# A change to a kernel

A Trainium2 kernel in raw Bass. Each change is traced through the code before it is run; then its result is given, and at the end why.

## The inputs

From the reference program:

~~~python
D_MODEL = 1024
BATCH = 1
SEQ = 512
DEPTH = 2
DEC_BATCH = 8
DEC_SEQ = 4
PAST_LEN = 4096
PAGE_SIZE = 128
HEAD_SIZE = 64
N_HEADS = D_MODEL // HEAD_SIZE
D_RWKV = N_HEADS * HEAD_SIZE
D_CONV = D_MODEL // 2
CONV_WIDTH = 31
LORA_DECAY = 64
LORA_ICLR = 64
LORA_GATE = 128
D_FF = 2816
SHIFT_W = 3 * D_RWKV + LORA_DECAY + LORA_ICLR + LORA_GATE
IN_W = SHIFT_W + 2 * D_CONV + 2 * D_MODEL
NORM_EPS = 1e-6
GN_EPS = 64e-5
LN_EPS = 1e-5
kernel_name = "rwkv7_conformer_conv_gated_hybrid_step"
_drawn_inputs = setup_inputs
def setup_inputs(seed: int = 0) -> dict:
    key = jax.random.key(seed)
    ks = iter(jax.random.split(key, 40))
    nrm = lambda shape, s: jax.random.normal(next(ks), shape, jnp.float32) * s
    gain = lambda shape: 1.0 + nrm(shape, 0.02)
    L, D, F, DA, DC = DEPTH, D_MODEL, D_FF, D_RWKV, D_CONV
    w0_base = jnp.linspace(-6.0, -1.0, DA, dtype=jnp.float32)
    return {
        'x_prompt': nrm((BATCH, SEQ, D), 1.0),
        'x_sample': nrm((DEC_BATCH, DEC_SEQ, D), 1.0),
        'state_wkv': nrm((L, DEC_BATCH, N_HEADS, HEAD_SIZE, HEAD_SIZE), 0.3),
        'state_shift': nrm((L, DEC_BATCH, D), 1.0),
        'state_conv': nrm((L, DEC_BATCH, CONV_WIDTH - 1, DC), 0.5),
        'ffn1_norm': gain((L, D)),
        'ffn1_w_gate': nrm((L, D, F), D ** -0.5),
        'ffn1_w_up': nrm((L, D, F), D ** -0.5),
        'ffn1_w_down': nrm((L, F, D), F ** -0.5),
        'mix_norm': gain((L, D)),
        'w_in': nrm((L, D, IN_W), D ** -0.5),
        'mu': jax.random.uniform(next(ks), (L, SHIFT_W), jnp.float32),
        'w0': w0_base[None, :] + nrm((L, DA), 0.1),
        'w_decay_up': nrm((L, LORA_DECAY, DA), 0.5 * LORA_DECAY ** -0.5),
        'a0': nrm((L, DA), 0.1),
        'w_iclr_up': nrm((L, LORA_ICLR, DA), 0.5 * LORA_ICLR ** -0.5),
        'w_gate_up': nrm((L, LORA_GATE, DA), LORA_GATE ** -0.5),
        'k_k': 0.85 + nrm((L, DA), 0.02),
        'k_a': gain((L, DA)),
        'r_k': nrm((L, N_HEADS, HEAD_SIZE), 0.1),
        'ln_x_g': gain((L, DA)),
        'ln_x_b': nrm((L, DA), 0.02),
        'conv_w': nrm((L, CONV_WIDTH, DC), CONV_WIDTH ** -0.5),
        'conv_b': nrm((L, DC), 0.02),
        'conv_ln_g': gain((L, DC)),
        'conv_ln_b': nrm((L, DC), 0.02),
        'w_conv_out': nrm((L, DC, D), DC ** -0.5),
        'w_out': nrm((L, D, D), D ** -0.5),
        'ffn2_norm': gain((L, D)),
        'ffn2_w_gate': nrm((L, D, F), D ** -0.5),
        'ffn2_w_up': nrm((L, D, F), D ** -0.5),
        'ffn2_w_down': nrm((L, F, D), F ** -0.5),
        'final_norm': gain((D,)),
    }
def setup_inputs(seed=0):
    import zlib
    import numpy as np
    out = dict(_drawn_inputs(seed))
    spreads = {}
    factors = {'ffn1_norm': 3.51,
     'ln_x_g': 30.956,
     'ln_x_b': 29.409,
     'conv_b': 3.168,
     'conv_ln_g': 20.618,
     'conv_ln_b': 20.585,
     'ffn2_norm': 5.147,
     'final_norm': 7.484,
     'r_k': 2.758}
    for name, (base, spread) in spreads.items():
        noise = np.random.default_rng([zlib.crc32(name.encode()), seed]).standard_normal(out[name].shape)
        drawn = base * np.exp(spread * noise) if base else spread * noise
        out[name] = __import__('jax').numpy.asarray(drawn.astype(out[name].dtype))
    for name, factor in factors.items():
        out[name] = (out[name] * factor).astype(out[name].dtype)
    return out
~~~

## The kernel

This version passes the check below. Parts that the changes do not touch are left out, as marked.

~~~python
from contextlib import ExitStack
import numpy as np
import concourse.bass as bass
# ... lines 4 to 9 stand in the diff
D = 1024
KT = D // 128
TP = 512
NB, NT = 8, 4
TS = NB * NT
T = TP + TS
TH = T + NB
N = 64
NH = D // N
DFF = 2816
FT = DFF // 128
DC = 512
CT = DC // 128
CW = 31
HIST = CW - 1
C = 64
NC = TP // C
PAIRS = NH // 2
LEVELS = 6
# ... lines 29 to 39 left out
Q_FFN1 = 0
Q_LORA = Q_FFN1 + FT
Q_CONV = Q_LORA + 1
Q_PAIR = Q_CONV + CT
Q_LATE = Q_PAIR + 2 * PAIRS
Q_OUT = Q_LATE + KT
Q_FFN2 = Q_OUT + KT // 2
Q_ALL = Q_FFN2 + FT
# ... lines 48 to 51 left out
class Steps:
    def __init__(self, sem, units, names, credit=2):
        self.sem, self.units, self.names, self.credit = sem, units, list(names), credit
    def after(self, l, unit, name):
        n = len(self.names)
        return (l * self.units + unit + self.credit) * n + self.names.index(name) + 1
def build(nc, xt, par, fnorm, shf, cs, s_in, wr, wpa, wpb, wl, wd, consts,
          y_out, wkvp_out, shift_out, convp_out, wkvs_out, convs_out):
    ctx = ExitStack()
    with ctx:
        def sb(name, shape):
            return ctx.enter_context(nc.sbuf_tensor(name, shape, F32))
        def sem(name):
            return ctx.enter_context(nc.semaphore(name))
# ... lines 66 to 73 stand in the diff
        shf_sb = sb("shf_sb", [128, L, KT, NB])
# ... lines 75 to 80 stand in the diff
        mask8 = K[:, K_MASK:K_MASK + 128]
        lev = K[:, K_LEV:K_LEV + LEVELS * C].rearrange("p (l t) -> p l t", l=LEVELS)
        i64 = K[:, K_I64:K_I64 + C]
        scan_keep = K[:, K_SCAN:K_SCAN + TP]
        eps_norm, eps_gn, eps_ln = (K[:, K_EPS + i:K_EPS + i + 1] for i in range(3))
        def P(name, i=0):
            return par_sb[:, bass.ds(COL[name] + i, 1)]
        class Take:
            def __init__(self, start):
                self.at = start
            def __call__(self, *dims):
                n = int(np.prod(dims))
                v = arena[:, self.at:self.at + n]
                self.at += n
                assert self.at <= 36896, self.at
                if len(dims) == 1:
                    return v
                names = "abcd"[:len(dims)]
# ... lines 99 to 107 stand in the diff
        UP = take(CT, HIST + TP)
        US = take(CT, NB, HIST + NT)
        DW = take(CT, T)
        SQT = take(PAIRS, 6, TS)
        SX = take(PAIRS, 3, TS)
        shared = take.at
        Y3 = take(3, TH + 1)
        D3 = take(3, T)
        LW, A, CC, PP, KQ, KK, KP, T1 = (take(T) for _ in range(8))
        GT, GA, GG, BON = take(T), take(T), take(T), take(T)
        PEND = take(NC)
        BK, BKH, ZV, AR, BKT, W = (take(NC, 128) for _ in range(6))
        GM = take(2, NC, 128)
        ML = [take(2, NC, C) for _ in range(2)]
        U, XI, AS = (take(2, NC // 2, C) for _ in range(3))
# ... lines 123 to 125 left out
        take = Take(shared)
        SS, M1, M2 = take(N, N), take(N, N), take(N, N)
        QA, QB = take(D), take(D)
        QT = take(6, NT, N)
        SA, SY, YT = take(N), take(NT, N), take(D)
        YF, YD, YR = take(PAIRS, TS), take(PAIRS, TS), take(PAIRS, TS)
        GB, OB = [take(T) for _ in range(2)], [take(T) for _ in range(2)]
        LQ = [D3[:, 0], D3[:, 1], KK, KP]
        CG = [KK, KP]
        def slots(x):
            return x.rearrange("p (e q) (s t) -> p e (q s) t", q=2, s=2)
        def tokens(x):
            return x[:, 0:TP].rearrange("p (e q t) -> p e q t", q=2, t=C)
        def bank2(s, n):
            return PS[:, 2 * s:2 * s + 2, 0:n]
# ... lines 141 to 147 stand in the diff
        q_put, q_got, y_put, y_got, s_out = (sem(n) for n in ("q_put", "q_got", "y_put", "y_got", "s_out"))
        gemm = Steps(sem("gemm_done"), 2 * Q_ALL, ["tile"], 4)
        xdone = Steps(sem("x_updated"), 3, [f"m{m}" for m in range(KT)], 1)
        norm_a = Steps(sem("norm_act"), 3, [f"sq{k}" for k in range(KT)] + ["rt"])
# ... lines 152 to 157 stand in the diff
        lora_a = Steps(sem("lora_act"), 1, ["y0", "y1", "tanh", "xa", "sg"])
        lora_g = Steps(sem("lora_pool"), 1, [f"d{i}{j}" for i in range(2) for j in range(3)])
        lora_v = Steps(sem("lora_dve"), 1, ["x0", "x1"])
        glu_a = Steps(sem("glu_act"), CT, ["sig"])
        glu_v = Steps(sem("glu_dve"), CT, ["u0", "u1", "us"])
        tap_v = Steps(sem("conv_tap"), CW, [f"{s}{c}" for c in range(CT) for s in "ps"])
        cln_p = Steps(sem("conv_ln_pe"), 1, ["mean", "var"])
        cln_a = Steps(sem("conv_ln_act"), 1, [f"sq{c}" for c in range(CT)] + ["rt"] + [f"out{c}" for c in range(CT)])
        cln_v = Steps(sem("conv_ln_dve"), 1, [f"dc{c}" for c in range(CT)] + ["ri"] + [f"n{c}" for c in range(CT)])
        fp = Steps(sem("front_pe"), PAIRS, ["kk", "dec", "gate", "icl", "g0", "tb", "g1", "tz", "bon"])
        fa = Steps(sem("front_act"), PAIRS, ["y0", "sqk", "rtk", "y1", "lw", "y2", "gt", "a", "p", "ip",
                                             "pw", "zv", "ga", "tb", "tz"])
        fg = Steps(sem("front_pool"), PAIRS, [f"d{i}{j}" for i in range(3) for j in range(3)]
                   + ["s_kk", "s_r", "s_v", "s_kp", "s_b", "s_gt", "s_ga"])
        fv = Steps(sem("front_dve"), PAIRS, ["x0", "inv0", "inv", "kk", "x1", "c", "x2", "t1", "kp", "b",
                                             "bk_b", "bk_k", "pend", "ar_a", "ar_0", "ar_r", "hat", "rk",
                                             "g0", "g1", "bon", "gg"])
        bon_g = Steps(sem("bonus_pool"), PAIRS, ["s"])
        hp = Steps(sem("head_norm_pe"), PAIRS, ["mean", "var"])
        ha = Steps(sem("head_norm_act"), PAIRS, ["sq", "rt"])
        hv = Steps(sem("head_norm_dve"), PAIRS, ["dc", "ri", "gn", "gnb", "ob", "z"])
        bp = Steps(sem("back_pe"), PAIRS, ["x0"] + [f"{s}{i}" for i in range(1, LEVELS) for s in "azt"][:-1]
                   + [f"{s}_{c}" for c in range(NC) for s in ("x", "sa", "s", "y")])
        bg = Steps(sem("back_pool"), PAIRS, [f"ml{i}" for i in range(1, LEVELS)])
        bv = Steps(sem("back_dve"), PAIRS,
                   ["m0l", "m0", "u0"] + [f"{s}{i}" for i in range(1, LEVELS) for s in "ux"][:-1]
                   + [f"{s}_{c}" for c in range(NC) for s in ("sa", "sl", "sh")])
        ba = Steps(sem("back_act"), PAIRS, ["x0"] + [f"a{i}" for i in range(1, LEVELS)]
                   + [f"{s}_{c}" for c in range(NC) for s in ("xs", "y")])
        late_a = Steps(sem("late_act"), KT, ["gb"])
        late_v = Steps(sem("late_dve"), KT, ["ob", "zp", "zs"])
        zero_g = Steps(sem("zeros_pool"), 1, ["y", "up", "zv", "s0"])
        sp_p = Steps(sem("sample_pe"), 1, ["tq0", "tq1", "ty", "mean", "var"])
        sp_a = Steps(sem("sample_act"), 1, ["qa", "qb", "yf", "sq", "rt"])
        SCAN = ["m", "sa", "u", "o", "v", "y", "r"]
        sp_v = Steps(sem("sample_dve"), NT, SCAN)
        sp_g = Steps(sem("sample_pool"), NT, ["sw", "vk"])
# ... lines 195 to 203 stand in the diff
            for s in ALL_STEPS[which]:
                eng.sem_inc(s.sem, len(s.names) * s.credit)
        def alone(eng):
            eng.sem_inc(waits_met, 1)
        def tile_after(l, q, half):
            return gemm.after(l, 2 * q + half, "tile")
# ... lines 210 to 215 stand in the diff
            sp.dma_start(K[:, :], consts).then_inc(const_load, 16)
            sp.dma_start(X[:, :, :], xt).then_inc(x_load, 16)
            sp.dma_start(fn_sb[:, :], fnorm).then_inc(const_load, 16)
# ... lines 219 to 244 stand in the diff
                ffn_loads(l, 0, Q_FFN1, 0)
                load_ring(l, Q_LORA, 0, wr_at(l, Q_LORA))
                sp.wait_ge(xdone.sem, xdone.after(l, 0, f"m{KT - 1}"))
                sp.dma_start(US.rearrange("p a b c -> p (a b c)"),
                             cs[bass.ds(l, 1)].rearrange("a p n -> p (a n)")).then_inc(mix_load, 16)
                with sp.Fori(0, CT // 2) as j:
                    for b in range(2):
                        load_ring(l, Q_CONV + b, j, wr_at(l, Q_CONV + b + 2 * j))
                sp.wait_ge(zero_g.sem, zero_g.after(l, 0, "zv"))
                sp.wait_ge(glu_v.sem, glu_v.after(l, CT - 1, "us"))
# ... lines 255 to 269 left out
                for i in range(6):
                    if i == 4:
                        sp.wait_ge(sp_a.sem, sp_a.after(l, 0, "qb"))
                    rows = QA[TS * i:TS * i + TS] if i < 4 else QB[TS * (i - 4):TS * (i - 4) + TS]
# ... lines 274 to 303 left out
        def _(pool):
# ... lines 305 to 357 left out
            def scan_step(l, t):
                pool.wait_ge(sp_v.sem, sp_v.after(l, t, "m"))
                pool.tensor_tensor(SS, SS, QT[:, 0, bass.ds(t, 1), :].broadcast_to([128, N, N]), ALU.mult
                                   ).then_inc(sp_g.sem, 1)
                pool.wait_ge(sp_v.sem, sp_v.after(l, t - 1, "v"))
# ... lines 363 to 369 stand in the diff
                pool.memset(UP[:, :, 0:HIST], 0.0).then_inc(zero_g.sem, 1)
                pool.memset(slots(ZV)[:, :, 0:4:3, :], 0.0).then_inc(zero_g.sem, 1)
                pool.memset(S0, 0.0).then_inc(zero_g.sem, 1)
                for i in range(2):
                    pool.wait_ge(lora_a.sem, lora_a.after(l, 0, f"y{i}"))
                    pool.wait_ge(zero_g.sem, zero_g.after(l, 0, "y"))
                    diff(l, lora_g, 0, i, Y3[:, i, :], D3[:, i, :])
                first_pair(l)
                with pool.Fori(0, PAIRS - 1) as p:
                    step_of_pairs(l, p)
                last_pair(l)
                pool.wait_ge(q_got, l * NB * 16 + NB * 16)
# ... lines 382 to 387 stand in the diff
            def tile(out, w, rhs, n, kt=KT):
                for half in range(2):
                    for k in range(kt):
                        last = pe.matmul(out[:, half, :], w[:, k, :], rhs[:, k, half * n:half * n + n],
                                         start=(k == 0), stop=(k == kt - 1))
                return last
            def norm(l, i):
                pe.wait_ge(xdone.sem, xdone.after(l, i - 1, "m4"))
                for k in range(KT):
                    pe.wait_ge(norm_a.sem, norm_a.after(l, i, f"sq{k}"))
                    for half in range(2):
# ... lines 399 to 425 stand in the diff
                alone(pe)
# ... lines 427 to 433 stand in the diff
                        tile(bank2(2 * b, T // 2), ring[q % 2][:, 0], H, T // 2).then_inc(gemm.sem, 1)
                        pe.wait_ge(glu_a.sem, glu_a.after(l, 2 * j + b - 2, "sig"))
                        tile(bank2(2 * b + 1, T // 2), ring[q % 2][:, 1], H, T // 2).then_inc(gemm.sem, 1)
            def over_channels(l, steps, name, slot, x):
                for c in range(CT):
                    pe.wait_ge(steps.sem, steps.after(l, *name(c)))
                    for half in range(2):
                        last = pe.matmul(bank2(slot, T // 2)[:, half, :], ones, x(c)[:, half * T // 2:half * T // 2 + T // 2],
                                         start=(c == 0), stop=(c == CT - 1), skip_group_check=True)
                last.then_inc(cln_p.sem, 1)
            def conv_mean(l):
                over_channels(l, tap_v, lambda c: (CW - 1, f"s{c}"), 0, lambda c: DW[:, c, :])
            def conv_var(l):
                over_channels(l, cln_a, lambda c: (0, f"sq{c}"), 1, lambda c: LQ[c])
            def wide(out, w, rhs):
                for half in range(2):
                    last = pe.matmul(out[:, half, :], w, rhs[:, half * T // 2:half * T // 2 + T // 2],
                                     start=True, stop=True)
                return last
            F0, F1 = (bank2(i, TH // 2) for i in range(2))
            G0, G1 = (bank2(i, T // 2) for i in range(2))
            def part(l, p, i, k0, k1):
                q = Q_PAIR + i // 2
# ... lines 457 to 463 stand in the diff
                        pe.wait_ge(fa.sem, fa.after(l, p - 1, "tb"))
                        pe.wait_ge(ha.sem, ha.after(l, p - 2, "rt"))
                    elif i == 2:
                        pe.wait_ge(fa.sem, fa.after(l, p, "rtk"))
                    else:
                        pe.wait_ge(fa.sem, fa.after(l, p, "a"))
                for k in range(k0, k1):
                    for half in range(2):
                        last = pe.matmul(out[:, half, :], ring[q % 2][:, i % 2, k, :], H[:, k, half * n:half * n + n],
                                         start=(k == 0), stop=(k == KT - 1), skip_group_check=True)
                if k1 == KT:
                    last.then_inc(gemm.sem, 1)
# ... lines 476 to 482 stand in the diff
                    pe.wait_ge(fa.sem, fa.after(l, p, "lw"))
                    wide(G1, ring_mem[q][:, 2 * D + 128:2 * D + 256], sg).then_inc(fp.sem, 1)
                else:
                    pe.wait_ge(fa.sem, fa.after(l, p, "y2"))
                    wide(G0, ring_mem[q][64:128, 2 * D:2 * D + 128], xwa[64:128]).then_inc(fp.sem, 1)
            def key_norm(l, p):
                pe.wait_ge(fv.sem, fv.after(l, p - 1, "bon"))
                pe.wait_ge(fa.sem, fa.after(l, p, "sqk"))
# ... lines 491 to 494 left out
            def gram(l, p, h):
                base = 6 - 6 * h
                for c in range(NC):
                    r = slice(64 * h, 64 * h + 64)
                    last = pe.matmul(PS[:, base + c // 4, (c % 4) * 128:(c % 4) * 128 + 128], BK[r, c, :], AR[r, c, :],
                                     start=True, stop=True)
                last.then_inc(fp.sem, 1)
            def token_major(base, x):
                for c in range(NC):
                    last = pe.transpose(PS[:, base + c // 4, (c % 4) * 128:(c % 4) * 128 + 128], x[:, c, :], ident)
# ... lines 505 to 531 left out
            def blocks(bank, w, x):
                for h in range(2):
                    for e in range(NC // 2):
                        for q in range(2):
                            r = slice(64 * q, 64 * q + 64)
                            at = (h * (NC // 2) + e) * C
                            last = pe.matmul(PS[r, bank, at:at + C], w[r, h, e if w.shape[2] < NC else 2 * e + q, :],
# ... lines 539 to 561 left out
            def chunk(l, p, c, fill):
# ... lines 563 to 589 left out
                for h in range(2):
                    last = pe.matmul(PS[64 * h:64 * h + 64, 7, 0:C], W[:, c, h * N:h * N + N], GM[:, h, c, C:2 * C],
# ... lines 592 to 594 left out
            def step_of_pairs(l, p, first=False):
                n = p + 1
                def rows(i):
# ... lines 598 to 603 left out
                def fill_level(i, s):
# ... lines 605 to 607 left out
                    if i < 4:
                        at = 3 * i - 1
# ... lines 610 to 624 left out
                def fill_chunk(c, s):
                    at = 3 * c + s
# ... lines 627 to 661 left out
            def late(l):
# ... lines 663 to 665 left out
                for g, rows in ((0, 128), (1, 64)):
                    if g == 1:
                        pe.wait_ge(ha.sem, ha.after(l, PAIRS - 1, "rt"))
                        alone(pe)
                    for p in range(PAIRS):
                        last = pe.transpose(PS[0:rows, 2 * g + p // 4, (p % 4) * 128:(p % 4) * 128 + 128],
                                            SQT[:, p, 4 * g:4 * g + rows // TS, :].rearrange("p a t -> p (a t)"), ident)
                    last.then_inc(sp_p.sem, 1)
                pe.wait_ge(cln_a.sem, cln_a.after(l, 0, f"out{CT - 1}"))
                pe.wait_ge(sp_a.sem, sp_a.after(l, 0, "qb"))
                pe.wait_ge(hv.sem, hv.after(l, PAIRS - 1, "z"))
                alone(pe)
# ... lines 678 to 684 stand in the diff
                        tile(bank2(2 * b + 1, T // 2), ring[q % 2][:, 1], DW, T // 2, CT).then_inc(gemm.sem, 1)
                pe.wait_ge(y_got, l * NB * 16 + NB * 16)
                pe.wait_ge(late_a.sem, late_a.after(l, KT - 1, "gb"))
                pe.wait_ge(late_v.sem, late_v.after(l, KT - 1, "ob"))
                alone(pe)
                for p in range(PAIRS):
                    last = pe.transpose(PS[:, 0, p * TS:(p + 1) * TS], YT[0:TS, p * 128:(p + 1) * 128], ident[0:TS, 0:TS])
                last.then_inc(sp_p.sem, 1)
                pe.wait_ge(sp_a.sem, sp_a.after(l, 0, "yf"))
                pe.matmul(PS[:, 2, 0:PAIRS * TS], blk, YF.rearrange("p a t -> p (a t)"), start=True, stop=True
                          ).then_inc(sp_p.sem, 1)
                pe.wait_ge(sp_a.sem, sp_a.after(l, 0, "sq"))
                pe.matmul(PS[:, 4, 0:PAIRS * TS], blk, YR.rearrange("p a t -> p (a t)"), start=True, stop=True
                          ).then_inc(sp_p.sem, 1)
            def mix_out(l):
                pe.wait_ge(spo_v.sem, spo_v.after(l, 0, "z"))
                alone(pe)
# ... lines 702 to 708 stand in the diff
            with pe.Fori(0, L) as l:
                norm(l, 0)
                ffn(l, 0, Q_FFN1)
                norm(l, 1)
                lora(l)
                conv_in(l)
                pe.wait_ge(lora_a.sem, lora_a.after(l, 0, "sg"))
                pe.wait_ge(glu_v.sem, glu_v.after(l, CT - 1, "us"))
# ... lines 717 to 726 left out
                ffn(l, 1, Q_FFN2)
            norm(L, 0)
        @block.scalar
        def _(act):
            grant(act, "act")
            def norm(l, i):
# ... lines 733 to 748 stand in the diff
                    act.activation(two(Y3[:, i, 1:1 + TH]), bank2(i, TH // 2), ACT.Copy).then_inc(lora_a.sem, 1)
                act.wait_ge(lora_v.sem, lora_v.after(l, 0, "x0"))
                act.activation(xwa[0:64], D3[0:64, 0, :], ACT.Tanh).then_inc(lora_a.sem, 1)
                act.activation(xwa[64:128], D3[64:128, 0, :], ACT.Copy).then_inc(lora_a.sem, 1)
                act.wait_ge(lora_v.sem, lora_v.after(l, 0, "x1"))
                act.activation(sg, D3[:, 1, :], ACT.Sigmoid).then_inc(lora_a.sem, 1)
            def glu(l):
                alone(act)
                with act.Fori(0, CT // 2) as j:
                    for b in range(2):
                        act.wait_ge(gemm.sem, tile_after(l, Q_CONV + b + 2 * j, 1))
# ... lines 760 to 791 left out
                act.wait_ge(fp.sem, fp.after(l, p, "gate"))
# ... lines 793 to 921 left out
            with act.Fori(0, L) as l:
# ... lines 923 to 929 left out
                alone(act)
                with act.Fori(1, PAIRS - 1) as p:
                    step_of_pairs(l, p)
                last_pair(l)
                late(l)
                norm(l, 2)
                ffn(l, 1, Q_FFN2)
            norm(L, 0)
# ... lines 938 to 970 stand in the diff
                    stt(D3[:, i, :], D3[:, i, :], P("mu", 24 + i), Y3[:, i, 1:1 + T], ALU.mult, ALU.add
                        ).then_inc(lora_v.sem, 1)
            def glu(l):
                dve.wait_ge(zero_g.sem, zero_g.after(l, 0, "up"))
                dve.wait_ge(mix_load, l * 16 + 16)
                alone(dve)
                h = T // 2
                with dve.Fori(0, CT // 2) as j:
# ... lines 979 to 1082 left out
                    dve.wait_ge(bv.sem, bv.after(l, p, "m0"))
# ... lines 1084 to 1315 left out
    wr, wpa, wpb, wl, wd = [], [], [], [], []
# ... lines 1317 to 1366 left out
~~~

## The check

Each version is built for the chip and then run in the instruction-level simulator with its race detector on. The run must end, and the outputs must be finite and agree with the reference within bounds. A version can fail by a data race, a semaphore race, a deadlock, NaN or inf, wrong values, a read of memory that it has not written, or a refusal by the build. The simulator fills memory that was never written with NaN and refuses most reads of bytes that still belong to an earlier tile.

## Change 1, to the kernel above

~~~diff
--- before.py
+++ after.py
@@ -4,6 +4,7 @@
 import concourse.mybir as mybir
 from concourse.alu_op_type import AluOpType as ALU
 F32 = mybir.dt.float32
+F32R = mybir.dt.float32r
 ACT = mybir.ActivationFunctionType
 AX = mybir.AxisListType
 L = 2
@@ -66,8 +67,15 @@
         scr_q = nc.dram_tensor("scr_q", [6 * TS, D], F32).ap()
         scr_y = nc.dram_tensor("scr_y", [NB * NH, NT * N], F32).ap()
         X = sb("X", [128, KT, T])
+        def shared_names(*tensors):
+            with ExitStack() as names:
+                return [names.enter_context(nc.sbuf_tensor(n, s, *(dt or (F32R,)))) for n, s, *dt in tensors]
+        H_hi, = shared_names(("H_hi", [128, KT, TH]))
         H = sb("H", [128, KT, TH])
-        ring_mem = [sb(f"ring{i}", [128, 2 * D + 256]) for i in range(2)]
+        ring_mem, W_lo = [], []
+        for i in range(2):
+            W_lo += shared_names((f"W_lo{i}", [128, 2, KT, 128]))
+            ring_mem.append(sb(f"ring{i}", [128, 2 * D + 256]))
         ring = [r[:, 0:2 * D].rearrange("p (a k m) -> p a k m", a=2, k=KT) for r in ring_mem]
         par_sb = sb("par_sb", [128, NPAR])
         fn_sb = sb("fn_sb", [128, KT])
@@ -75,6 +83,14 @@
         sho = sb("sho", [128, L, KT, 1 + NB])
         K = sb("K", [128, K_ALL])
         NR = sb("NR", [128, T])
+        mid_hi, mid_lo, H_lo, W_hi0, W_hi1 = shared_names(
+            ("mid_hi", [128, FT, T]), ("mid_lo", [128, FT, T]), ("H_lo", [128, KT, T]),
+            ("W_hi0", [128, 2, KT, 128]), ("W_hi1", [128, 2, KT, 128]))
+        W_hi = [W_hi0, W_hi1]
+        (_, D_lo1, D_hi0, D_hi1, gated, D_lo0) = shared_names(
+            ("mids", [128, 2 * FT * T]), ("D_lo1", [128, FT, 128]), ("D_hi0", [128, FT, 128]),
+            ("D_hi1", [128, FT, 128]), ("gated", [128, 2, T], F32), ("D_lo0", [128, FT, 128]))
+        D_hi, D_lo = [D_hi0, D_hi1], [D_lo0, D_lo1]
         arena = sb("arena", [128, 36896])
         PS = ctx.enter_context(nc.psum_tensor("PS", [128, 8, 512], F32))
         ident, ones, blk = (K[:, a:a + 128] for a in (K_ID, K_ONE, K_BLK))
@@ -99,9 +115,13 @@
                 return v.rearrange(f"p ({' '.join(names)}) -> p {' '.join(names)}",
                                    **{k: d for k, d in zip(names, dims)})
         take = Take(0)
-        mid = take(FT, T)
-        dring = [take(FT, 128) for _ in range(2)]
-        gsil = [take(T) for _ in range(2)]
+        take(2 * FT * T)
+        H_raw = Take(take.at)(KT, T)
+        d1 = take(FT, 128)
+        take(2 * FT * 128)
+        take(2 * T)
+        gsil = [gated[:, i, :] for i in range(2)]
+        dring = [take(FT, 128), d1]
         take = Take(0)
         Z = take(KT, T)
         xwa, sg = take(T), take(T)
@@ -141,7 +161,7 @@
         def two(a):
             return a.rearrange("p (a b) -> p a b", a=2)
         const_load, par_load, x_load = sem("const_load"), sem("par_load"), sem("x_load")
-        ring_load = [sem(f"ring_load{i}") for i in range(2)]
+        ring_load = [[sem(f"ring_load{i}_{half}") for half in range(2)] for i in range(2)]
         d_load = [sem(f"d_load{i}") for i in range(2)]
         mix_load, s_load = sem("mix_load"), sem("s_load")
         out_done, conv_out_done = sem("out_done"), sem("conv_out_done")
@@ -152,6 +172,15 @@
         norm_p = Steps(sem("norm_pe"), 3, ["ss"])
         norm_v = Steps(sem("norm_dve"), 3, ["ri"] + [f"h{k}" for k in range(KT)])
         prev_v = Steps(sem("shift_dve"), 1, ["prev", "out0", "out1"])
+        hhi_a = Steps(sem("h_hi_act"), 2, [f"k{k}" for k in range(KT)])
+        hlo_g = Steps(sem("h_lo_pool"), 2, [f"k{k}" for k in range(3)])
+        hlo_v = Steps(sem("h_lo_dve"), 2, [f"k{k}" for k in range(3, KT)])
+        whi_a = Steps(sem("w_hi_act"), 2 * FT, ["gate", "up"])
+        wlo_v = Steps(sem("w_lo_dve"), 2 * FT, ["gate", "up"])
+        mhi_a = Steps(sem("mid_hi_act"), 2 * FT, ["hi"])
+        mlo_v = Steps(sem("mid_lo_dve"), 2 * FT, ["lo"])
+        dhi_a = Steps(sem("d_hi_act"), 2 * KT, ["p0", "p1"])
+        dlo_v = Steps(sem("d_lo_dve"), 2 * KT, ["p0", "p1"])
         silu_a = Steps(sem("ffn_silu"), 2 * FT, ["silu"])
         mul_v = Steps(sem("ffn_mul"), 2 * FT, ["mul"])
         down_p = Steps(sem("down_pe"), 2 * KT, ["down"])
@@ -195,9 +224,9 @@
         spo_v = Steps(sem("sample_out"), 1, ["dc", "ri", "gn", "g", "b", "ob", "og", "oa", "z"])
         ALL_STEPS = {
             "pe": [gemm, norm_p, down_p, cln_p, fp, bp, hp, sp_p],
-            "act": [norm_a, silu_a, lora_a, glu_a, cln_a, fa, ba, ha, late_a, sp_a],
-            "dve": [xdone, norm_v, prev_v, mul_v, lora_v, glu_v, tap_v, cln_v, fv, bv, hv, late_v, sp_v, spo_v],
-            "pool": [lora_g, fg, bg, bon_g, sp_g, zero_g],
+            "act": [norm_a, hhi_a, whi_a, mhi_a, dhi_a, silu_a, lora_a, glu_a, cln_a, fa, ba, ha, late_a, sp_a],
+            "dve": [xdone, norm_v, hlo_v, wlo_v, mlo_v, dlo_v, prev_v, mul_v, lora_v, glu_v, tap_v, cln_v, fv, bv, hv, late_v, sp_v, spo_v],
+            "pool": [hlo_g, lora_g, fg, bg, bon_g, sp_g, zero_g],
         }
         waits_met = sem("waits_met")
         def grant(eng, which):
@@ -210,6 +239,7 @@
         RING_N = [(Q_ALL - i + 1) // 2 for i in range(2)]
         def ring_value(l, q0, j=0):
             return (l * RING_N[q0 % 2] + q0 // 2 + j + 1) * 16
+        HALF = FT // 2
         block = ctx.enter_context(nc.Block())
         @block.sync
         def _(sp):
@@ -219,26 +249,35 @@
             sp.dma_start(shf_sb[:, :, :, :], shf).then_inc(const_load, 16)
             def load_ring(l, q0, j, src):
                 q = q0 + 2 * j
-                sp.wait_ge(gemm.sem, tile_after(l, q - 2, 1))
-                sp.dma_start(ring_mem[q0 % 2][:, 0:src.shape[-1]], src).then_inc(ring_load[q0 % 2], 16)
+                n = src.shape[-1]
+                for half, cols in enumerate((slice(0, D), slice(D, n))):
+                    sp.wait_ge(gemm.sem, tile_after(l, q - 2, half))
+                    sp.dma_start(ring_mem[q0 % 2][:, cols], src[:, cols]).then_inc(ring_load[q0 % 2][half], 16)
             def row(w, i):
                 return w[bass.ds(i, 1)].rearrange("a p n -> p (a n)")
             def wr_at(l, i):
                 return row(wr, l * WR_ALL + i)
+            def load_down(l, f, b, j):
+                sp.dma_start(dring[b].rearrange("p k m -> p (k m)"),
+                             wd[bass.ds(l * 2 * KT + f * KT + 2 * j + b, 1)].rearrange("a p n -> p (a n)")
+                             ).then_inc(d_load[b], 16)
             def ffn_loads(l, f, q0, i0):
                 alone(sp)
                 with sp.Fori(0, FT // 2) as j:
                     for b in range(2):
                         load_ring(l, q0 + b, j, wr_at(l, i0 + b + 2 * j))
-                if f == 1:
-                    sp.wait_ge(xdone.sem, xdone.after(l, 1, f"m{KT - 1}"))
+                for b in range(2):
+                    if b == 0:
+                        sp.wait_ge(down_p.sem, down_p.after(l, f * KT - 2, "down"))
+                    else:
+                        sp.wait_ge(gemm.sem, tile_after(l, q0 + FT - 1, 1))
+                    alone(sp)
+                    load_down(l, f, b, 0)
                 alone(sp)
-                with sp.Fori(0, KT // 2) as j:
+                with sp.Fori(1, KT // 2) as j:
                     for b in range(2):
                         sp.wait_ge(down_p.sem, down_p.after(l, f * KT + 2 * j + b - 2, "down"))
-                        sp.dma_start(dring[b].rearrange("p k m -> p (k m)"),
-                                     wd[bass.ds(l * 2 * KT + f * KT + 2 * j + b, 1)].rearrange("a p n -> p (a n)")
-                                     ).then_inc(d_load[b], 16)
+                        load_down(l, f, b, j)
             with sp.Fori(0, L) as l:
                 sp.wait_ge(xdone.sem, xdone.after(l, -1, f"m{KT - 1}"))
                 sp.dma_start(par_sb[:, :], par[bass.ds(l, 1)].rearrange("a p n -> p (a n)")).then_inc(par_load, 16)
@@ -363,7 +402,12 @@
                 pool.tensor_tensor(M2, QT[:, 2, bass.ds(t, 1), :].rearrange("p a n -> p n a").broadcast_to([128, N, N]),
                                    QT[:, 1, bass.ds(t, 1), :].broadcast_to([128, N, N]), ALU.mult
                                    ).then_inc(sp_g.sem, 1)
+            def ffn_rows(l, f):
+                for k in range(3):
+                    pool.wait_ge(hhi_a.sem, hhi_a.after(l, f, f"k{k}"))
+                    pool.tensor_tensor(H_lo[:, k, :], H_raw[:, k, :], H_hi[:, k, 0:T], ALU.subtract).then_inc(hlo_g.sem, 1)
             with pool.Fori(0, L) as l:
+                ffn_rows(l, 0)
                 pool.wait_ge(xdone.sem, xdone.after(l, 0, f"m{KT - 1}"))
                 alone(pool)
                 pool.memset(Y3[:, :, 0:1], 0.0).then_inc(zero_g.sem, 1)
@@ -382,6 +426,7 @@
                 alone(pool)
                 with pool.Fori(0, NT) as t:
                     scan_step(l, t)
+                ffn_rows(l, 1)
         @block.tensor
         def _(pe):
             grant(pe, "pe")
@@ -399,27 +444,54 @@
                         last = pe.matmul(bank2(0, T // 2)[:, half, :], ones, H[:, k, half * T // 2:half * T // 2 + T // 2],
                                          start=(k == 0), stop=(k == KT - 1), skip_group_check=True)
                 last.then_inc(norm_p.sem, 1)
+            def split_tile(out, w_hi, w_lo, x_hi, x_lo, ks, kt):
+                n = T // 2
+                for k in ks:
+                    for half in range(2):
+                        cols = slice(half * n, half * n + n)
+                        pe.matmul(out[:, half, :], w_hi[:, k, :], x_hi[:, k, cols],
+                                  start=(k == 0), stop=False, skip_group_check=True)
+                    for half in range(2):
+                        cols = slice(half * n, half * n + n)
+                        pe.matmul(out[:, half, :], w_hi[:, k, :], x_lo[:, k, cols],
+                                  start=False, stop=False, skip_group_check=True)
+                    for half in range(2):
+                        cols = slice(half * n, half * n + n)
+                        last = pe.matmul(out[:, half, :], w_lo[:, k, :], x_hi[:, k, cols],
+                                         start=False, stop=(k == kt - 1), skip_group_check=True)
+                return last
             def ffn(l, f, q0):
-                pe.wait_ge(norm_v.sem, norm_v.after(l, 2 * f, f"h{KT - 1}"))
+                pe.wait_ge(hlo_g.sem, hlo_g.after(l, f, "k2"))
+                pe.wait_ge(hlo_v.sem, hlo_v.after(l, f, f"k{KT - 1}"))
                 alone(pe)
                 with pe.Fori(0, FT // 2) as j:
                     for b in range(2):
-                        pe.wait_ge(ring_load[(q0 + b) % 2], ring_value(l, q0 + b, j))
-                        pe.wait_ge(silu_a.sem, silu_a.after(l, f * FT + 2 * j + b - 2, "silu"))
-                        tile(bank2(2 * b, T // 2), ring[(q0 + b) % 2][:, 0], H, T // 2).then_inc(gemm.sem, 1)
-                        pe.wait_ge(mul_v.sem, mul_v.after(l, f * FT + 2 * j + b - 2, "mul"))
-                        tile(bank2(2 * b + 1, T // 2), ring[(q0 + b) % 2][:, 1], H, T // 2).then_inc(gemm.sem, 1)
-                pe.wait_ge(mul_v.sem, mul_v.after(l, f * FT + FT - 1, "mul"))
+                        t = f * FT + 2 * j + b
+                        s = (q0 + b) % 2
+                        pe.wait_ge(wlo_v.sem, wlo_v.after(l, t, "gate"))
+                        pe.wait_ge(silu_a.sem, silu_a.after(l, t - 2, "silu"))
+                        split_tile(bank2(2 * b, T // 2), W_hi[s][:, 0], W_lo[s][:, 0], H_hi, H_lo, range(KT), KT
+                                   ).then_inc(gemm.sem, 1)
+                        pe.wait_ge(wlo_v.sem, wlo_v.after(l, t, "up"))
+                        pe.wait_ge(mul_v.sem, mul_v.after(l, t - 2, "mul"))
+                        split_tile(bank2(2 * b + 1, T // 2), W_hi[s][:, 1], W_lo[s][:, 1], H_hi, H_lo, range(KT), KT
+                                   ).then_inc(gemm.sem, 1)
+                pe.wait_ge(mlo_v.sem, mlo_v.after(l, f * FT + FT - 1, "lo"))
                 alone(pe)
                 with pe.Fori(0, KT // 4) as j:
                     for b in range(4):
-                        pe.wait_ge(d_load[b % 2], ((l * 2 + f) * (KT // 2) + 2 * j + b // 2 + 1) * 16)
-                        pe.wait_ge(xdone.sem, xdone.after(l, 2 * f, "m0") + 4 * j + b - 4)
-                        tile(bank2(b, T // 2), dring[b % 2], mid, T // 2, FT).then_inc(down_p.sem, 1)
+                        m = 4 * j + b
+                        pe.wait_ge(xdone.sem, xdone.after(l, 2 * f, "m0") + m - 4)
+                        for h in range(2):
+                            pe.wait_ge(dlo_v.sem, dlo_v.after(l, f * KT + m, f"p{h}"))
+                            last = split_tile(bank2(b, T // 2), D_hi[b % 2], D_lo[b % 2], mid_hi, mid_lo,
+                                              range(h * HALF, h * HALF + HALF), FT)
+                        last.then_inc(down_p.sem, 1)
             def lora(l):
                 pe.wait_ge(norm_v.sem, norm_v.after(l, 1, f"h{KT - 1}"))
                 pe.wait_ge(prev_v.sem, prev_v.after(l, 0, "prev"))
-                pe.wait_ge(ring_load[Q_LORA % 2], ring_value(l, Q_LORA))
+                for half in range(2):
+                    pe.wait_ge(ring_load[Q_LORA % 2][half], ring_value(l, Q_LORA))
                 for i in range(2):
                     tile(bank2(i, TH // 2), ring[Q_LORA % 2][:, i], H, TH // 2).then_inc(gemm.sem, 1)
             def conv_in(l):
@@ -427,7 +499,8 @@
                 with pe.Fori(0, CT // 2) as j:
                     for b in range(2):
                         q = Q_CONV + b
-                        pe.wait_ge(ring_load[q % 2], ring_value(l, q, j))
+                        for half in range(2):
+                            pe.wait_ge(ring_load[q % 2][half], ring_value(l, q, j))
                         if b == 0:
                             pe.wait_ge(lora_a.sem, lora_a.after(l, 0, "y1"))
                         pe.wait_ge(glu_v.sem, glu_v.after(l, 2 * j + b - 2, "us"))
@@ -457,7 +530,8 @@
                 out, n = ((F0, TH // 2), (F1, TH // 2), (F0, TH // 2), (G0, T // 2))[i]
                 if k0 == 0:
                     if i % 2 == 0:
-                        pe.wait_ge(ring_load[q % 2], ring_value(l, q, p))
+                        for half in range(2):
+                            pe.wait_ge(ring_load[q % 2][half], ring_value(l, q, p))
                     if i == 0:
                         pe.wait_ge(fv.sem, fv.after(l, p - 1, "g1"))
                     elif i == 1:
@@ -476,7 +550,8 @@
             def low_rank(l, p, name):
                 q = (Q_PAIR + 1) % 2
                 if name == "dec":
-                    pe.wait_ge(ring_load[q], ring_value(l, Q_PAIR + 1, p))
+                    for half in range(2):
+                        pe.wait_ge(ring_load[q][half], ring_value(l, Q_PAIR + 1, p))
                     pe.wait_ge(fa.sem, fa.after(l, p, "y1"))
                     wide(G1, ring_mem[q][0:64, 2 * D:2 * D + 128], xwa[0:64]).then_inc(fp.sem, 1)
                 elif name == "gate":
@@ -678,7 +753,8 @@
                 with pe.Fori(0, KT // 2) as j:
                     for b in range(2):
                         q = Q_LATE + b
-                        pe.wait_ge(ring_load[q % 2], ring_value(l, q, j))
+                        for half in range(2):
+                            pe.wait_ge(ring_load[q % 2][half], ring_value(l, q, j))
                         pe.wait_ge(late_a.sem, late_a.after(l, 2 * j + b - 2, "gb"))
                         tile(bank2(2 * b, T // 2), ring[q % 2][:, 0], H, T // 2).then_inc(gemm.sem, 1)
                         pe.wait_ge(late_v.sem, late_v.after(l, 2 * j + b - 2, "ob"))
@@ -702,7 +778,8 @@
                 with pe.Fori(0, KT // 4) as j:
                     for b in range(4):
                         q = Q_OUT + b // 2
-                        pe.wait_ge(ring_load[q % 2], ring_value(l, q, j))
+                        for half in range(2):
+                            pe.wait_ge(ring_load[q % 2][half], ring_value(l, q, j))
                         pe.wait_ge(xdone.sem, xdone.after(l, 1, "m0") + 4 * j + b - 4)
                         tile(bank2(b, T // 2), ring[q % 2][:, b % 2], Z, T // 2).then_inc(gemm.sem, 1)
             pe.wait_ge(const_load, 48)
@@ -733,16 +810,53 @@
                 for k in range(KT):
                     act.wait_ge(xdone.sem, xdone.after(l, i - 1, f"m{k}"))
                     act.activation(H[:, k, 0:T], X[:, k, :], ACT.Square).then_inc(norm_a.sem, 1)
+                if i % 2 == 0 and l is not L:
+                    split_weights(l, i // 2, (Q_FFN1, Q_FFN2)[i // 2], 0, 0, 0)
                 act.wait_ge(norm_p.sem, norm_p.after(l, i, "ss"))
                 act.activation(two(NR[:, :]), bank2(0, T // 2), ACT.Sqrt, scale=1.0 / D, bias=eps_norm
                                ).then_inc(norm_a.sem, 1)
+            def split_weights(l, f, q0, j, b, u):
+                s = (q0 + b) % 2
+                act.wait_ge(ring_load[s][u], ring_value(l, q0 + b, j))
+                act.activation(W_hi[s][:, u], ring[s][:, u], ACT.Copy).then_inc(whi_a.sem, 1)
+            def split_down(l, f, b, j, q0):
+                act.wait_ge(d_load[b], ((l * 2 + f) * (KT // 2) + j + 1) * 16)
+                for h in range(2):
+                    ks = slice(h * HALF, h * HALF + HALF)
+                    act.activation(D_hi[b][:, ks], dring[b][:, ks], ACT.Copy).then_inc(dhi_a.sem, 1)
             def ffn(l, f, q0):
+                split_weights(l, f, q0, 0, 0, 1)
+                for k in range(KT):
+                    act.wait_ge(norm_v.sem, norm_v.after(l, 2 * f, f"h{k}"))
+                    act.activation(H_hi[:, k, 0:T], H_raw[:, k, :], ACT.Copy).then_inc(hhi_a.sem, 1)
+                def silu(t, b):
+                    act.wait_ge(gemm.sem, tile_after(l, q0 + t, 0))
+                    act.wait_ge(mlo_v.sem, mlo_v.after(l, f * FT + t - 2, "lo"))
+                    act.activation(two(gsil[b]), bank2(2 * b, T // 2), ACT.Silu).then_inc(silu_a.sem, 1)
+                def mid_high(t, b):
+                    act.wait_ge(mul_v.sem, mul_v.after(l, f * FT + t, "mul"))
+                    act.activation(mid_hi[:, bass.ds(t, 1), :].rearrange("p a t -> p (a t)"), gsil[b], ACT.Copy
+                                   ).then_inc(mhi_a.sem, 1)
                 alone(act)
-                with act.Fori(0, FT // 2) as j:
+                with act.Fori(0, FT // 2 - 1) as j:
                     for b in range(2):
-                        act.wait_ge(gemm.sem, tile_after(l, q0 + b + 2 * j, 0))
-                        act.wait_ge(mul_v.sem, mul_v.after(l, f * FT + 2 * j + b - 2, "mul"))
-                        act.activation(two(gsil[b]), bank2(2 * b, T // 2), ACT.Silu).then_inc(silu_a.sem, 1)
+                        silu(2 * j + b, b)
+                        for u in range(2):
+                            split_weights(l, f, q0, j + b, 1 - b, u)
+                        mid_high(2 * j + b, b)
+                silu(FT - 2, 0)
+                for u in range(2):
+                    split_weights(l, f, q0, FT // 2 - 1, 1, u)
+                mid_high(FT - 2, 0)
+                silu(FT - 1, 1)
+                act.wait_ge(gemm.sem, tile_after(l, q0 + FT - 1, 1))
+                split_down(l, f, 0, 0, q0)
+                mid_high(FT - 1, 1)
+                alone(act)
+                with act.Fori(0, KT // 2 - 1) as j:
+                    split_down(l, f, 1, j, q0)
+                    split_down(l, f, 0, j + 1, q0)
+                split_down(l, f, 1, KT // 2 - 1, q0)
             def lora(l):
                 for i in range(2):
                     act.wait_ge(gemm.sem, tile_after(l, Q_LORA, i))
@@ -938,33 +1052,65 @@
         @block.vector
         def _(dve):
             grant(dve, "dve")
-            mid2 = mid.rearrange("p t (a b) -> p (t a) b", a=2)
             X2 = X[:, :, :].rearrange("p t (a b) -> p (t a) b", a=2)
             def tt(out, a, b, op):
                 return dve.tensor_tensor(out, a, b, op)
             def stt(out, a, s, b, op0, op1):
                 return dve.scalar_tensor_tensor(out, a, s, b, op0, op1)
             def norm(l, i, gain):
+                if i % 2 == 0 and l is not L:
+                    split_weights(l, i // 2, (Q_FFN1, Q_FFN2)[i // 2], 0, 0, 0)
+                rows = H_raw if i % 2 == 0 and l is not L else H
                 dve.wait_ge(norm_a.sem, norm_a.after(l, i, "rt"))
                 dve.reciprocal(NR[:, :], NR[:, :]).then_inc(norm_v.sem, 1)
                 dve.wait_ge(norm_v.sem, norm_v.after(l, i, "ri"))
                 for k in range(KT):
-                    stt(H[:, k, 0:T], X[:, k, :], gain(k), NR[:, :], ALU.mult, ALU.mult).then_inc(norm_v.sem, 1)
+                    stt(rows[:, k, 0:T], X[:, k, :], gain(k), NR[:, :], ALU.mult, ALU.mult).then_inc(norm_v.sem, 1)
+            def split_weights(l, f, q0, j, b, u):
+                s = (q0 + b) % 2
+                dve.wait_ge(whi_a.sem, whi_a.after(l, f * FT + 2 * j + b, ("gate", "up")[u]))
+                tt(W_lo[s][:, u], ring[s][:, u], W_hi[s][:, u], ALU.subtract).then_inc(wlo_v.sem, 1)
+            def split_down(l, f, b, j):
+                for h in range(2):
+                    ks = slice(h * HALF, h * HALF + HALF)
+                    dve.wait_ge(dhi_a.sem, dhi_a.after(l, f * KT + 2 * j + b, f"p{h}"))
+                    tt(D_lo[b][:, ks], dring[b][:, ks], D_hi[b][:, ks], ALU.subtract).then_inc(dlo_v.sem, 1)
             def ffn(l, f, q0):
+                for k in range(3, KT):
+                    dve.wait_ge(hhi_a.sem, hhi_a.after(l, f, f"k{k}"))
+                    tt(H_lo[:, k, :], H_raw[:, k, :], H_hi[:, k, 0:T], ALU.subtract).then_inc(hlo_v.sem, 1)
+                split_weights(l, f, q0, 0, 0, 1)
+                def product(t, b):
+                    dve.wait_ge(silu_a.sem, silu_a.after(l, f * FT + t, "silu"))
+                    dve.wait_ge(gemm.sem, tile_after(l, q0 + t, 1))
+                    tt(two(gsil[b]), two(gsil[b]), bank2(2 * b + 1, T // 2), ALU.mult).then_inc(mul_v.sem, 1)
+                def mid_low(t, b):
+                    dve.wait_ge(mhi_a.sem, mhi_a.after(l, f * FT + t, "hi"))
+                    at = bass.ds(t, 1)
+                    tt(mid_lo[:, at, :].rearrange("p a t -> p (a t)"), gsil[b],
+                       mid_hi[:, at, :].rearrange("p a t -> p (a t)"), ALU.subtract).then_inc(mlo_v.sem, 1)
+                def update(m, b):
+                    dve.wait_ge(down_p.sem, down_p.after(l, f * KT + m, "down"))
+                    x = X2[:, bass.ds(2 * m, 2), :]
+                    stt(x, bank2(b, T // 2), 0.5, x, ALU.mult, ALU.add).then_inc(xdone.sem, 1)
                 alone(dve)
-                with dve.Fori(0, FT // 2) as j:
+                with dve.Fori(0, FT // 2 - 1) as j:
                     for b in range(2):
-                        t = 2 * j + b
-                        dve.wait_ge(silu_a.sem, silu_a.after(l, f * FT + t, "silu"))
-                        dve.wait_ge(gemm.sem, tile_after(l, q0 + t, 1))
-                        tt(mid2[:, bass.ds(2 * t, 2), :], two(gsil[b]), bank2(2 * b + 1, T // 2), ALU.mult
-                           ).then_inc(mul_v.sem, 1)
-                with dve.Fori(0, KT // 4) as j:
-                    for b in range(4):
-                        m = 4 * j + b
-                        dve.wait_ge(down_p.sem, down_p.after(l, f * KT + m, "down"))
-                        x = X2[:, bass.ds(2 * m, 2), :]
-                        stt(x, bank2(b, T // 2), 0.5, x, ALU.mult, ALU.add).then_inc(xdone.sem, 1)
+                        for u in range(2):
+                            split_weights(l, f, q0, j + b, 1 - b, u)
+                        product(2 * j + b, b)
+                        mid_low(2 * j + b, b)
+                for u in range(2):
+                    split_weights(l, f, q0, FT // 2 - 1, 1, u)
+                product(FT - 2, 0)
+                mid_low(FT - 2, 0)
+                product(FT - 1, 1)
+                split_down(l, f, 0, 0)
+                mid_low(FT - 1, 1)
+                for m in range(KT):
+                    if m < KT - 1:
+                        split_down(l, f, (m + 1) % 2, (m + 1) // 2)
+                    update(m, m % 4)
             def lora(l):
                 for i in range(2):
                     dve.wait_ge(lora_g.sem, lora_g.after(l, 0, f"d{i}2"))
~~~

### Trace

1. The diff in order.
- `F32R` is added.
- `shared_names` opens tensors and closes them, so `H_hi` and `W_lo0/1` get names over `H` and the rings. `mid_hi`, `mid_lo`, `H_lo`, `W_hi`, `D_hi`, `D_lo` and `gated` get names over `arena`.
- The arena's FFN carve changes. `ring_load` becomes four semaphores. Nine `Steps` are added, each listed in `ALL_STEPS`.
- Sync: ring loads go in halves; down loads are split into first and later ones.
- Pool: `ffn_rows`. PE: `split_tile`, a new `ffn`, waits on both ring halves.
- Act: high parts and a reshaped `ffn`. DVE: low parts, `H_raw`, unrolled `update`.

2. Do the aliases line up? FT*T = 22*544 = 11968. In elements, `mid_hi` is 0..11968, `mid_lo` ..23936, `H_lo` 23936..28288, `W_hi0` ..30336 and `W_hi1` ..32384. The second list gives `D_lo1` 23936..26752, `D_hi0` ..29568, `D_hi1` ..32384, `gated` ..33472 and `D_lo0` ..36288. The arena takes give `H_raw` at 23936, `d1` at 23936 and `dring[0]` at 33472 after 2*2816 and 1088. These match, and 36288 is below 36896. Nothing is allocated between the temporary names and the tensor beneath. Persistent allocations do not grow.

3. Who writes each new name before its first read? `W_hi` comes from act's Copy, and `W_lo[s][:, u]` is `ring - W_hi` in place. `H_lo` has rows 0..2 from pool and 3..7 from DVE, all after `hhi_a`. `mid_hi` comes from act and `mid_lo` from DVE. Both `D` halves are written per `p0`, `p1`. All matmul operands are F32R outputs of an engine write, on SBUF. No pool instruction touches PSUM.

4. Do the weight counts match? Norm issues t=0 gate and `ffn` issues t=0 up. In the loop, j=0 gives t=1 (j, b=1) and t=2 (j+1, b=0); j=5 gives 11, 12; j=9 gives 19, 20; the tail gives 21. That is 22 tiles of two, equal to `2 * FT` units over two FFNs. DVE issues the same sequence. `Q_FFN2` = 55, so its first slot is 1, and `ring_value` gives 55//2+1 = 28 loads, the number of odd tiles through 55.

5. Can a half be reloaded too early? The half-0 load of q waits for `tile_after(l, q - 2, 0)`. The gate tile reads only half 0 of `W_hi` and `W_lo`, and it followed `wlo_v`, `whi_a` and `ring_load`. Act's rewrite of `W_hi` waits for that new load, so it also follows the read. For the mixer, part i uses half i%2 and increments gemm once. The low-rank columns 2D.. lie in half 1; `icl` feeds `fa "a"`, which part 3 awaits, so they are read before gemm of half 1. At l=1, q=0, ring 0 was last used by q=76, but sync first waits for `xdone` of the previous layer. Closed.

6. One DMA semaphore with two loads in flight? Each half's next load follows a gemm that followed its own `ring_load` wait. `d_load[b]` follows `down_p` two steps back, but for the first `dring[1]` load, which follows gemm of tile 21 up. The Trainium skill's DMA page warns about intermediate counts; no `ring_load` or `d_load` count is shared by two loads here.

7. Gate/up dependency cycle? For trip j=0: act does silu 0 and splits tile 1, DVE splits 1, product 0 releases `mul_v`, act writes `mid_hi` 0, DVE `mid_lo` 0. Then silu 1 needs gate 1, which needs `wlo_v` 1, already done. Split 2 needs ring load 2, which needs gemm 0 in both halves, issued. Trip 9 repeats this for 18, 19 and splits 20. The tail splits 21, then products 20 and 21. No cycle. `gsil[b]` is overwritten only after `mlo_v` t-2.

8. Down phase. Sync loads `dring[0]` after the ring loads and `dring[1]` after gemm of tile 21 up. `dring[1]` covers `H_lo`, whose last reader is that gemm. `D_hi0` overlaps the tail of `H_lo` and `W_hi0`; act waits for the same gemm first. Act issues `split_down` 0 before `mid_high(21)`; DVE issues product 21, then split 0, then `mid_low(21)`, a consistent order. DVE at m=0 splits 1 and updates 0; at m=1 it splits 2, whose load needs down 0; at m=6 it splits 7; at m=7 only the update remains. PE down m needs `dlo_v` m and `xdone` m-4, both available. No hang.

9. PSUM. Each half of `bank2` is its own bank of 272 columns. `start` is set only at k=0 on the first product of each half, and stop only on k=21 or 7. This agrees with the skill's PSUM page on the first matmul of a group clearing the `has_written` bits of its bank. The down slots 0..3 cover all eight banks; `mlo_v` 21 implies that every gate and up bank was read.

10. `H_hi` over `H`: norm squares live there until `norm_p`. Act writes `H_hi` after `norm_v`, thus after the ones matmul. Columns T..TH are untouched. Next squares wait for `xdone` of f's updates, so PE has finished.

11. Mixer memory under the new FFN names. `W_hi1` at 30336 overlays YT, YF, GB and OB; act writes it after all squares, which wait for `xdone` m7 of the mixer, itself behind `spo_v "z"`. `H_raw` at 23936 overlays M2 and QA, in the same order. Pool's `ffn_rows(l, 1)` stands after the scan and waits for `hhi_a`. After FFN 1, the memsets wait for m7.

12. DMA readers: SS (13176..17272) already lay under the old `dring`, so the earlier code had to order its store before an FFN load. The lines that place `STO` and store it are left out; `dring[0]` now reaches 34779..36288, where it may lie. No printed line shows an unordered access there.

13. `norm(L, 0)` skips the split because `l is not L` is false, and uses `H`. PE, act and DVE agree. Grants cover all nine new steps.

14. Values: hi·hi + hi·lo + lo·hi drops only lo·lo, so the error stays near fp32 size.

15. Forecast: the riskiest access is the load of `dring[1]` over `H_lo`, closed by `tile_after(l, q0 + FT - 1, 1)`. A data race on an unprinted `STO` store is the remaining possibility; a pass is expected.

Verdict before the run: it passes the check (chance of passing: 77 in 100).

### Result

The version passed the check.

## Why change 1 passed

A near version failed with a semaphore race:

~~~text
SemaphoreRace: Activation (I-5759) waits for semaphore $103 ring_load0 >= 16, which can be met by SP (I-100) (incremented it to 16) and also by SP (I-112) (incremented it to 32): on hardware the wait may pass after either.
~~~

From that version to this one (the hunks that bear on the fault; 8 others are left out):

~~~diff
--- before.py
+++ after.py
@@ -162,5 +162,5 @@
             return a.rearrange("p (a b) -> p a b", a=2)
         const_load, par_load, x_load = sem("const_load"), sem("par_load"), sem("x_load")
-        ring_load = [sem(f"ring_load{i}") for i in range(2)]
+        ring_load = [[sem(f"ring_load{i}_{half}") for half in range(2)] for i in range(2)]
         d_load = [sem(f"d_load{i}") for i in range(2)]
         mix_load, s_load = sem("mix_load"), sem("s_load")
@@ -239,5 +239,5 @@
         RING_N = [(Q_ALL - i + 1) // 2 for i in range(2)]
         def ring_value(l, q0, j=0):
-            return (l * RING_N[q0 % 2] + q0 // 2 + j + 1) * 32
+            return (l * RING_N[q0 % 2] + q0 // 2 + j + 1) * 16
         HALF = FT // 2
         block = ctx.enter_context(nc.Block())
@@ -253,5 +253,5 @@
                 for half, cols in enumerate((slice(0, D), slice(D, n))):
                     sp.wait_ge(gemm.sem, tile_after(l, q - 2, half))
-                    sp.dma_start(ring_mem[q0 % 2][:, cols], src[:, cols]).then_inc(ring_load[q0 % 2], 16)
+                    sp.dma_start(ring_mem[q0 % 2][:, cols], src[:, cols]).then_inc(ring_load[q0 % 2][half], 16)
             def row(w, i):
                 return w[bass.ds(i, 1)].rearrange("a p n -> p (a n)")
@@ -813,5 +818,5 @@
             def split_weights(l, f, q0, j, b, u):
                 s = (q0 + b) % 2
-                act.wait_ge(ring_load[s], ring_value(l, q0 + b, j) - 16 * (1 - u))
+                act.wait_ge(ring_load[s][u], ring_value(l, q0 + b, j))
                 act.activation(W_hi[s][:, u], ring[s][:, u], ACT.Copy).then_inc(whi_a.sem, 1)
             def split_down(l, f, b, j, q0):
~~~

The easiest thing to break is act's start on the gate half of a ring tile while the up half is still loading. `load_ring` issues two DMAs. For tile 0 in layer 0 their gemm waits need 1 and 2, and the grant of `len(s.names) * s.credit` = 4 meets both at once, so both loads can be in flight.

In the near version both add 16 to the one `ring_load0`, and act waits for `ring_value` 32 minus 16 = 16 before copying `ring[s][:, 0]`. The message says that wait can be met by I-100 (to 16) and by I-112 (to 32). The message does not name their code, but the first two increments of `ring_load0` in SP's order, to 16 and to 32, are the gate and up loads of tile 0.

The deciding rule is in the message, and in the Trainium skill's DMA page: two DMAs in flight on one semaphore let a count meant for the first alone pass before the first has landed, so a load that is awaited alone while another is in flight needs its own.

Here `.then_inc(ring_load[q0 % 2][half], 16)` and `act.wait_ge(ring_load[s][u], ring_value(l, q0 + b, j))` give each half its own count. Within a layer its next load waits for `tile_after(l, q - 2, half)`, a gemm behind the previous load's wait; between layers sync first waits for `xdone` of the previous layer. Mixer users wait for both halves. The passing run shows no race in the simulator; a chip run is not run.

The trace in hindsight. The forecast was right. Step 6 decided it, with step 5: each half's next load follows a gemm that followed that half's own load wait, and no `ring_load` or `d_load` count is shared by two loads in flight.

Step 12 rested on the left-out placement of `STO` and its store, and step 15 kept that doubt open; the run reports no such race in the simulator. Step 5's use of `icl` ahead of `fa` "a" also leans partly on left-out act lines.

To carry over. When one load is cut into two DMAs so that a consumer can start on the first part, check that each part has its own semaphore, or that the second is not issued before the first part's wait is met or the first part's load has completed.
